# A change to a kernel

A Trainium2 kernel in Tile. Each change is traced through the code before it is run; then its result is given, and at the end why.

## The inputs

From the reference program:

~~~python
D_MODEL = 1024
BATCH = 1
SEQ = 256
DEPTH = 2
N_MIXERS = 2
HEAD_DIM = 64
N_HEADS = D_MODEL // HEAD_DIM
MIX_WIDTH = N_HEADS * HEAD_DIM
N_KV_A = max(1, N_HEADS // 8)
N_KV_B = max(1, N_HEADS // 4)
WINDOW = 128
MOBA_BLOCK = 256
MOBA_TOPK = 3
MOBA_Q_CHUNK = 16
ROPE_THETA = 10000.0
NORM_EPS = 1e-5
NEG = -1e30
N_LAYERS_A = (DEPTH + 1) // 2
N_LAYERS_B = DEPTH // 2
IN_A = 2 * MIX_WIDTH + 2 * N_KV_A * HEAD_DIM
IN_B = 2 * MIX_WIDTH + 2 * N_KV_B * HEAD_DIM
N_ATTN_HEADS = 8
N_KV_HEADS = 2
GQA_GROUP = N_ATTN_HEADS // N_KV_HEADS
ATTN_WIDTH = N_ATTN_HEADS * HEAD_DIM
KV_WIDTH = N_KV_HEADS * HEAD_DIM
ROPE_DIM = HEAD_DIM // 4
ROPE_THETA_2 = 500000.0
DILATED_PATTERNS = ((128, 1), (512, 4), (2048, 16))
ATTN_BLOCK = 128
SSM_HEAD_DIM = 64
SSM_HEADS = 16
SSM_INNER = SSM_HEADS * SSM_HEAD_DIM
SSM_GROUPS = 2
D_STATE = 128
CONV_WIDTH = 4
CHUNK = 128
CONV_CH = SSM_INNER + 2 * SSM_GROUPS * D_STATE
MIX_WIDTH_2 = ATTN_WIDTH + SSM_INNER
Q_END = ATTN_WIDTH
def setup_inputs(seed=0):
    out = dict(first_inputs(seed))
    for name, value in second_inputs(seed + 1).items():
        if name != "x":
            out[name + "_2"] = value
    return out
def setup_inputs(seed=0):
    import zlib
    import numpy as np
    out = dict(_drawn_inputs(seed))
    spreads = {}
    factors = {'norm_g': 4.859,
     'conv_b_2': 4.152,
     'ssm_norm_2': 2.849,
     'norm_ffn_2': 3.151,
     'final_norm_2': 2.86}
    for name, (base, spread) in spreads.items():
        noise = np.random.default_rng([zlib.crc32(name.encode()), seed]).standard_normal(out[name].shape)
        drawn = base * np.exp(spread * noise) if base else spread * noise
        out[name] = __import__('jax').numpy.asarray(drawn.astype(out[name].dtype))
    for name, factor in factors.items():
        out[name] = (out[name] * factor).astype(out[name].dtype)
    return out
~~~

## The kernel

This version passes the check below. Parts that the changes do not touch are left out, as marked.

~~~python
import math
from contextlib import ExitStack
import numpy as np
import concourse.bacc as bacc
import concourse.bass as bass
import concourse.tile as tile
from concourse import mybir
from concourse.bass_utils import run_bass_kernel_spmd
F32 = mybir.dt.float32
F32R = mybir.dt.float32r
I32 = mybir.dt.int32
AF = mybir.ActivationFunctionType
OP = mybir.AluOpType
P = 128
S = 256
# ... lines 16 to 27 left out
V_SN = V_FN + 8
V_DS = V_SN + 16
V_CB = V_DS + 16
V_CW = V_CB + 24
V_SK = V_CW + 96
V_DB = V_SK + 16
# ... lines 34 to 36 left out
C_L = C_ID + P
C_U = C_L + P
C_MA = C_U + P
C_MB = C_MA + 384
C_MD = C_MB + 384
C_T1 = C_MD + 384
C_IV = C_T1 + 4 * S
C_SG = C_IV + 1
# ... lines 45 to 50 stand in the diff
    def __getattr__(self, op):
        fn = getattr(self.real, op)
        if op == "dma_start":
            return fn
        def call(*args, **kw):
# ... lines 56 to 58 left out
class Engines:
    def __init__(self, build, nc):
        self.sync = nc.sync
        self.tensor = Engine(build, "PE", nc.tensor)
        self.vector = Engine(build, "DVE", nc.vector)
        self.scalar = Engine(build, "ACT", nc.scalar)
        self.gpsimd = Engine(build, "POOL", nc.gpsimd)
class Chain:
    def __init__(self, gen, ready):
        self.gen = gen
        self.ready = ready
        self.last = {}
class Timed(dict):
    def __init__(self, build):
        super().__init__()
        self.build = build
        self.at = {}
    def __setitem__(self, key, value):
        super().__setitem__(key, value)
# ... lines 78 to 89 stand in the diff
        self.nc = Engines(self, tc.nc)
        self.clk = dict(PE=0.0, DVE=0.0, ACT=0.0, POOL=0.0)
        self.cur = Chain(None, 0.0)
        self.cur.start = 0.0
        self.count = 0
        self.io = io
        self.n = 0
        self.phase = "i"
        def pool(name, bufs, **kw):
# ... lines 99 to 108 stand in the diff
        self.pp = pool("psum", 8, **psum)
# ... lines 110 to 115 stand in the diff
        self.dma_i = self.cast_i = self.cast_k = self.cast_slot = 0
        self.seg_i = self.seg_k = self.slot = 0
        self.dma_at = 1700.0
        self.units = {}
        self.bubbles = {}
    def name(self, s):
# ... lines 122 to 129 stand in the diff
    def small(self, n=2):
        return self.sp.tile([P, n], F32, tag=f"s{n}", name=self.name("s"), bufs=24)
    def bank(self, kind, shape):
        return self.pp.tile(list(shape), F32, tag="b", name=self.name("p"))
    def cost(self, eng, op, args, kw):
        out = kw.get("out", args[0] if args else None)
# ... lines 136 to 139 left out
        cols = sum(1 for x in aps if x is not out and len(x.shape) == 2 and x.shape[1] == 1 and n > 1)
        psum = any(bass.MemoryType.PSUM in str(getattr(getattr(x, "tensor", x), "space", "")) for x in aps)
        if eng == "PE":
# ... lines 143 to 150 left out
        if eng == "ACT":
            acc = "accum_out" in kw
            return (52.0 if psum else 93.0) + 0.833 * n + 93.0 * cols
# ... lines 154 to 158 left out
    def account(self, eng, op, args, kw):
# ... lines 160 to 162 left out
        end = start + self.cost(eng, op, args, kw)
        self.clk[eng] = end
        self.count += 1
        c.last[eng] = end + self.HOP
# ... lines 167 to 181 left out
    def take(self, kind):
        while self.bank_at(kind) is None or self.bank_at(kind) > self.clk["PE"]:
            yield "poll"
        self.grab(kind)
    def give(self, kind):
        self.banks.append(self.cur.ready)
        self.used[kind] -= 1
    def get(self, *keys):
        while not all(k in self.res for k in keys):
            yield "poll"
        self.cur.ready = max([self.cur.ready] + [self.res.at[k] for k in keys])
        if self.cur.ready > self.clk["PE"]:
            yield "wait"
    def step_sides(self):
        more = True
        nxt = []
        while more:
            more = False
            nxt = []
            for c in list(self.sides):
# ... lines 202 to 207 stand in the diff
                c.last = {}
                issued = self.count
                try:
                    r = next(c.gen)
                except StopIteration:
                    self.sides.remove(c)
                    r = "end"
# ... lines 215 to 217 left out
        return min(nxt) if nxt else None
    def seg(self, key, w, unit, k0, k1, kt, xkey, done, mode="T", last=None):
        for a in range(k0, k1, 8):
            self.plan.append(dict(key=key, w=w, unit=unit, k0=a, k1=min(a + 8, k1), kt=kt, xkey=xkey, done=done,
                                  mode=mode, phase=self.phase))
    def feed_dma(self, cut=1):
        s = self.plan[self.dma_i]
        before = self.cur
        n = s["k1"] - s["k0"]
        if "raw" not in s:
            s["raw"] = self.wraw.tile([P, n, S], F32, tag="raw", name=self.name("raw"))
# ... lines 229 to 234 left out
        else:
            self.load(s["raw"][:, a:a + m, :], s["w"][s["unit"], :, s["k0"] + a:s["k0"] + a + m, :], 1024 * m)
# ... lines 237 to 240 left out
        self.dma_i += 1
    def feed(self):
        nc = self.nc
        while self.dma_i < len(self.plan) and self.dma_i - self.cast_i < self.RAW:
# ... lines 245 to 259 stand in the diff
            self.cur.start = at
            nc.scalar.activation(hi, raw, AF.Copy)
            nc.vector.tensor_sub(lo, raw, hi.bitcast(F32))
            for i in range(n):
                s["parts"][k + i] = (hi[:, i, :], lo[:, i, :], self.cur.ready)
            self.cast_k += n
            self.cast_slot += n
            if s["k0"] + self.cast_k == s["k1"]:
                self.cast_i += 1
                self.cast_k = 0
    def slot_ready(self):
        s = self.plan[self.seg_i]
        k = s["k0"] + self.seg_k
        if (s["xkey"], k) not in self.x or k not in s.get("parts", ()):
            return None
        t = max(self.x.at[s["xkey"], k], s["parts"][k][2])
# ... lines 276 to 281 left out
    def emit_slot(self):
# ... lines 283 to 285 left out
        k = s["k0"] + self.seg_k
        kt = s["kt"]
        hi, lo, at = s["parts"].pop(k)
        self.cur = Chain(None, at)
        self.cur.start = at
        xh, xl = self.x[s["xkey"], k]
        if k == 0:
            self.grab("mm")
            self.units[s["key"]] = self.bank("mm", (16, S) if s["mode"] == "dt" else (P, 2, S))
        ps = self.units[s["key"]]
        for m in range(1 if s["mode"] == "dt" else 2):
            c = slice(m * P, (m + 1) * P)
            if s["mode"] == "T":
                trio = ((hi[:, c], xh), (hi[:, c], xl), (lo[:, c], xh))
            elif s["mode"] == "dt":
                trio = ((hi, xh), (hi, xl), (lo, xh))
            else:
                trio = ((xh[:, c], hi), (xl[:, c], hi), (xh[:, c], lo))
            out = ps if s["mode"] == "dt" else ps[:, m, :]
            for i, (a, b) in enumerate(trio):
                nc.tensor.matmul(out, a, b, start=(k == 0 and m == 0 and i == 0), stop=(k == kt - 1 and i == 2),
# ... lines 307 to 312 stand in the diff
        if k == kt - 1:
            self.go(s["done"](ps))
    def run_plan(self):
        while self.seg_i < len(self.plan) or self.sides:
            self.feed()
            nxt = self.step_sides()
            now = self.clk["PE"]
# ... lines 320 to 325 left out
            key = self.plan[self.seg_i]["key"] if self.seg_i < len(self.plan) else "end"
            later = [x for x in self.banks if x > now]
            later += [x for x in (t, nxt) if x is not None and x > now]
            assert later, (key, self.used, self.banks, len(self.sides))
            self.clk["PE"] = min(later)
            self.bubbles[key] = self.bubbles.get(key, 0.0) + self.clk["PE"] - now
    def setup(self):
        nc, io = self.nc, self.io
        self.cst = self.cp.tile([P, NCST], F32, name="cst")
        self.vec = self.cp.tile([P, NV], F32, name="vec")
        self.ident = self.cst[:, C_ID:C_ID + P]
        self.t1 = self.cst[:, C_T1:C_T1 + 4 * S].rearrange("p (t s) -> p t s", s=S)
# ... lines 338 to 357 left out
    def v(self, off, i):
        return self.vec[:, off + i:off + i + 1]
    def rotary_tables(self):
# ... lines 361 to 367 left out
        nc.vector.tensor_scalar(ang, ang, self.cst[:, C_IV:C_IV + 1], None, op0=OP.mult)
# ... lines 369 to 374 left out
        for quarter, shift in ((0.25, math.pi / 2), (0.0, 0.0)):
            kk = self.f((P, S), n="kk")
            nc.vector.tensor_scalar(kk, ang, float(np.float32(1.0 / TWO_PI)), quarter, op0=OP.mult, op1=OP.add)
            nc.vector.tensor_scalar(kk, kk, MAGIC, None, op0=OP.add)
            nc.vector.tensor_scalar(kk, kk, MAGIC, None, op0=OP.subtract)
            yield 1
            rr = self.f((P, S), n="rr")
            nc.vector.scalar_tensor_tensor(rr, kk, -c1, ang, op0=OP.mult, op1=OP.add)
            nc.vector.scalar_tensor_tensor(rr, kk, -c2, rr, op0=OP.mult, op1=OP.add)
            yield 1
            nc.vector.scalar_tensor_tensor(rr, kk, -c3, rr, op0=OP.mult, op1=OP.add)
            if shift:
                nc.vector.tensor_scalar(rr, rr, float(np.float32(shift)), None, op0=OP.add)
            nc.vector.tensor_scalar(rr, rr, lim, -lim, op0=OP.min, op1=OP.max)
            rs.append(rr)
            yield 1
        for i in range(2):
            nc.scalar.activation(self.t2[:, 2 + i, :], rs[i], AF.Sin)
# ... lines 393 to 398 stand in the diff
        xh, xl = self.xr(), self.xr()
        g = self.vec if g is None else g
        gi = [g[:, off + 2 * u + i:off + 2 * u + i + 1] for i in range(2)]
        for i in range(2):
            nc.scalar.activation(xh[:, i, :], h[:, i, :], AF.Copy, scale=gi[i])
        yield 1
        for i in range(2):
            nc.vector.scalar_tensor_tensor(xl[:, i, :], h[:, i, :], gi[i], xh[:, i, :].bitcast(F32),
                                           op0=OP.mult, op1=OP.subtract)
            self.x[key, 2 * u + i] = (xh[:, i, :], xl[:, i, :])
    def columns(self, accs, ns):
        nc = self.nc
        sms = []
        for acc in accs:
# ... lines 413 to 418 stand in the diff
        for j, sm in enumerate(sms):
# ... lines 420 to 425 stand in the diff
        if len(accs) == 2:
            t2 = self.small()
            nc.vector.tensor_scalar(t2, ps[:, 2:4], 1.0 / ns, None, op0=OP.mult)
        t = self.small()
        nc.vector.tensor_scalar(t, ps[:, 0:2], 1.0 / ns, EPS, op0=OP.mult, op1=OP.add)
        self.give("tr")
        rc = self.small()
        nc.gpsimd.tensor_tensor(rc, t, self.mhalf, op=OP.pow)
        cols.append(rc)
        if t2 is not None:
# ... lines 436 to 438 left out
            nc.vector.tensor_scalar(t2, t2, EPS, None, op0=OP.add)
            r2 = self.small()
            nc.gpsimd.tensor_tensor(r2, t2, self.mhalf, op=OP.pow)
# ... lines 442 to 444 left out
            cols.append(rr)
        return cols
    def rows(self, rc, key, half=True):
        nc = self.nc
        yield from self.take("tr")
        pr = self.bank("tr", (P, S))
        for b in range(2):
            nc.tensor.matmul(pr[:, b * P:(b + 1) * P], rc[:, b:b + 1].to_broadcast([P, P]), self.ident,
                             start=True, stop=True)
        yield 1
        row = self.f((P, S), n="row")
        nc.vector.tensor_copy(row, pr)
        if half:
            rh = self.f((P, S), n="rowh")
# ... lines 459 to 472 stand in the diff
        if self.clk["ACT"] <= self.clk["DVE"] + 100.0:
            self.nc.scalar.activation(out, src, AF.Copy, scale=scale)
        else:
            self.nc.vector.tensor_scalar(out, src, scale, None, op0=OP.mult)
    def both(self, row):
        return row[:, None, :].to_broadcast([P, 2, S])
    def tables(self, base, row, key):
        nc = self.nc
        for i, n in ((1, "tk"), (0, "tq")):
# ... lines 482 to 487 stand in the diff
        rot, a = self.f((P, nt, S), n="rot"), self.f((P, nt, S), n="rope")
        c = tab[:, 0:1, :].to_broadcast([P, nt, S])
        s = tab[:, 1:2, :].to_broadcast([P, nt, S])
        nc.vector.stream_shuffle(rot, ps, mask)
        yield 1
        nc.vector.tensor_mul(a, ps, c)
        if give:
            self.give("mm")
        yield 1
# ... lines 497 to 502 stand in the diff
        vt = self.f((P, S), n="vt")
        nc.vector.tensor_mul(vt, ps, row)
        yield 1
        yield from self.take("tr")
# ... lines 507 to 512 stand in the diff
        self.give("tr")
        self.res[key] = vk
    def kv_unit(self, key, base, mask):
        def done(ps):
            yield 1
            yield from self.get(("tk", key))
            row = self.res["row", key]
            yield from self.rope(ps[:, 0:1, :], 1, self.res["tk", key], mask, ("k", key), give=False)
            yield from self.v_tokens(ps[:, 1, :], row, ("v", key))
            self.give("mm")
        return done
    def q_unit(self, key, u, mask):
        def done(ps):
            yield 1
            yield from self.get(("tq", key))
            yield from self.rope(ps, 2, self.res["tq", key], mask, ("q", key, u))
        return done
    def gate_unit(self, key, u):
        def done(ps):
            nc = self.nc
            yield 1
            yield from self.get(("rowh", key))
            zh, t = self.f(n="zh"), self.f(n="gt")
            nc.vector.tensor_mul(zh, ps, self.both(self.res["rowh", key]))
            self.give("mm")
            yield self.LAG
# ... lines 539 to 552 stand in the diff
        parts = ((0, slice(0, 128)), (1, slice(128, 384)))
        for i, c in parts:
            nc.vector.tensor_tensor_reduce(
                out=sm[:, c], in0=sc[:, c], in1=self.cst[:, mask + c.start:mask + c.stop], scale=1.0,
                scalar=(BIG if sink is None else self.nsk[:, sink:sink + 1]),
                op0=OP.add, op1=OP.min, accum_out=mn[:, i:i + 1])
        self.give("sc")
        yield self.LAG
        for i, c in parts:
            nc.scalar.activation(pe[:, c], sm[:, c], AF.Exp, bias=mn[:, i:i + 1], scale=-1.0,
                                 accum_out=sums[:, i:i + 1])
# ... lines 564 to 569 stand in the diff
        inv = self.small()
        nc.vector.reciprocal(inv, sums)
        for i, c in parts:
            self.scaled(pe[:, c], pe[:, c], inv[:, i:i + 1])
        yield self.LAG
        yield from self.take("tr")
        tr = self.bank("tr", (P, 384))
# ... lines 577 to 582 stand in the diff
        self.give("tr")
        self.res["pt", key] = pt
    def attention(self, key, units, kname, vcols, mask, sinks, finish):
        nc = self.nc
        for u in range(units):
            yield from self.get(("q", key, u), ("k", key), ("v", key))
            q = self.res["q", key, u]
            for j in range(2):
# ... lines 591 to 597 stand in the diff
    def pv(self, key, u, j, vcols, finish):
        nc = self.nc
        yield from self.get(*[("pt", (key, u, j, hf)) for hf in range(2)])
        if j == 0:
            yield from self.take("pv")
            self.res["po", key, u] = self.bank("pv", (P, 2, S))
        else:
            yield from self.get(("po", key, u))
        yield 1
        po = self.res["po", key, u]
        for b in range(2):
            c, d = ((slice(0, 256), slice(0, 256)), (slice(128, 256), slice(256, 384)))[b]
            for hf in range(2):
# ... lines 611 to 616 stand in the diff
    def split(self, o, key, u):
        nc = self.nc
        oh, ol = self.r(), self.r()
# ... lines 620 to 625 stand in the diff
        def finish(u, po):
# ... lines 627 to 632 stand in the diff
        return finish
    def out_unit(self, key, u, hkey, hnext, scale, final=False):
        def done(ps):
            nc = self.nc
            yield 1
            yield from self.get(("h", hkey, u))
            hn = self.hp.tile([P, 2, S], F32, tag="h", name=self.name("h"))
            nc.vector.tensor_add(hn, ps, self.res["h", hkey, u])
            self.give("mm")
            self.res["h", hnext, u] = hn
            yield 1
            if u == 3:
                self.go(self.squares(hn, hnext, u))
            if scale is not None:
                self.go(self.split_scaled(hn, u=u, key=hnext, **scale(u)))
            if u < 3:
                self.go(self.squares(hn, hnext, u))
        return done
    def squares(self, h, key, u):
        nc = self.nc
        kinds = ("sq", "sg") if key == "m0" else ("sq",)
        sqs = []
        for kind in kinds:
# ... lines 656 to 658 left out
            else:
                for i in range(2):
                    nc.scalar.activation(sq[:, i, :], h[:, i, :], AF.Square, scale=self.v(V_FG, 2 * u + i))
            sqs.append(sq)
        yield 1
        for kind, sq in zip(kinds, sqs):
# ... lines 665 to 678 stand in the diff
        def unit(i, done, mode="T"):
            self.seg(("a", i), w, i, 0, KT, KT, "a", done, mode)
        unit(0, self.kv_unit("a", self.t1, mask))
        unit(1, self.q_unit("a", 0, mask))
        unit(2, self.q_unit("a", 1, mask))
        unit(5, self.gate_unit("a", 0))
        unit(3, self.q_unit("a", 2, mask))
        unit(6, self.gate_unit("a", 1))
        unit(4, self.q_unit("a", 3, mask))
        unit(7, self.gate_unit("a", 2))
        unit(8, self.gate_unit("a", 3))
        def side():
            yield from self.get(("row", "a"), "t1")
            yield from self.tables(self.t1, self.res["row", "a"], "a")
            yield from self.get(("v", "a"), ("k", "a"))
            k, v = self.res["k", "a"], self.res["v", "a"]
            yield from self.attention("a", 4, lambda u: k[:, 0, :], lambda u, b, hf: v[:, b, 64 * hf:64 * hf + 64],
                                      C_MA, lambda u, j, hf: 2 * u + j + 8 * hf, self.gated_finish("a", "ao"))
        self.go(side())
    def v_unit_tok(self, key):
        def done(ps):
            yield 1
            yield from self.get(("rc", key))
            rc = self.res["rc", key]
            vt = self.f(n="vt")
# ... lines 704 to 709 stand in the diff
        def done(ps):
            yield 1
            yield from self.get(("tk", key))
            yield from self.rope(ps, 2, self.res["tk", key], mask, ("k", key))
        return done
    def plan_b(self):
        w = self.io["wb"]
        mask = [(i + 16) % 32 for i in range(32)]
        def unit(i, done, mode="T"):
            self.seg(("b", i), w, i, 0, KT, KT, "b", done, mode)
        unit(0, self.k_unit("b", mask))
        unit(1, self.v_unit_tok("b"), "tok")
        unit(2, self.q_unit("b", 0, mask))
        unit(3, self.q_unit("b", 1, mask))
        unit(6, self.gate_unit("b", 0))
        unit(4, self.q_unit("b", 2, mask))
        unit(7, self.gate_unit("b", 1))
        unit(5, self.q_unit("b", 3, mask))
        unit(8, self.gate_unit("b", 2))
        unit(9, self.gate_unit("b", 3))
        def side():
            yield from self.get(("row", "b"))
            yield from self.tables(self.t1, self.res["row", "b"], "b")
            yield from self.get(("v", "b"), ("k", "b"))
# ... lines 734 to 740 left out
    def conv_unit(self, l, t0, key):
        def done(ps):
            nc = self.nc
            mk = f"m{l}"
            yield 1
            yield from self.get(("row", mk))
            up = self.up.tile([P, 2, S + 4], F32, tag="u", name=self.name("u"))
            nc.gpsimd.memset(up[:, :, 0:3], 0.0)
            nc.vector.tensor_mul(up[:, :, 3:3 + S], ps, self.both(self.res["row", mk]))
            self.give("mm")
            yield self.LAG
# ... lines 752 to 755 left out
            for i in range(2):
                b = self.vec2[:, l * 12 + t0 + i:l * 12 + t0 + i + 1]
                nc.scalar.activation(acc[:, i, :], up[:, i, 3:3 + S], AF.Identity, bias=b, scale=wc(i, 3))
            yield self.LAG
            for j in range(3):
                for i in range(2):
                    nc.vector.scalar_tensor_tensor(acc[:, i, :], up[:, i, j:j + S], wc(i, j), acc[:, i, :],
                                                   op0=OP.mult, op1=OP.add)
                yield 1
            t = self.f(n="xs")
            yield 1
# ... lines 767 to 772 stand in the diff
        return self.sp.tile([P, 2, 16], F32, tag="t32", name=self.name("t"), bufs=12)
    def dt_unit(self, l):
        def done(ps):
            nc = self.nc
            mk = f"m{l}"
            yield 1
            dT = self.sp.tile([16, S], F32, tag="dT", name=self.name("dT"), bufs=1)
            nc.scalar.activation(dT, ps, AF.Copy)
            self.give("mm")
            yield 1
            yield from self.take("tr")
            tr = self.bank("tr", (P, 2, 16))
            for b in range(2):
                nc.tensor.transpose(tr[:, b, :], dT[:, b * P:(b + 1) * P], self.ident[0:16, 0:16])
            yield 1
            yield from self.get(("rc", mk))
            rc = self.res["rc", mk]
            d = self.t3()
            bias = self.vec[:, V_DB + 16 * l:V_DB + 16 * l + 16]
            for b in range(2):
                nc.vector.scalar_tensor_tensor(d[:, b, :], tr[:, b, :], rc[:, b:b + 1], bias, op0=OP.mult, op1=OP.add)
            self.give("tr")
            yield 1
            e = self.t3()
# ... lines 797 to 806 left out
            nc.vector.tensor_scalar(s, w2, 2.0 / 15, 2.0 / 13, op0=OP.mult, op1=OP.add)
            for c in (11, 9, 7, 5, 3, 1):
                nc.vector.tensor_mul(s, s, w2)
                yield 1
                nc.vector.tensor_scalar(s, s, 2.0 / c, None, op0=OP.add)
# ... lines 812 to 814 left out
            dt, a = self.t3(), self.t3()
            nc.vector.scalar_tensor_tensor(dt, d, 0.0, s, op0=OP.max, op1=OP.add)
            yield 1
            for b in range(2):
                nc.vector.scalar_tensor_tensor(a[:, b, :], dt[:, b, :], -1.0, self.ea[:, 16 * l:16 * l + 16],
                                               op0=OP.mult, op1=OP.mult)
            self.res["dt", l] = dt
            yield 1
            yield from self.take("tr")
            ps2 = self.bank("tr", (P, 3, 16))
            for c in range(2):
                nc.tensor.matmul(ps2[:, c, :], self.cst[:, C_U:C_U + P], a[:, c, :], start=True, stop=True,
                                 skip_group_check=True)
# ... lines 828 to 899 stand in the diff
        for c in range(2):
            for i in range(2):
                nc.tensor.transpose(tr[:, c, i, :], xu[:, i, c * P:(c + 1) * P], self.ident)
        yield 1
        g = self.f((P, 2, 4, 64), n="xg")
        for c in range(2):
            nc.vector.tensor_mul(g[:, c, :, :], tr[:, c, :, :].rearrange("p i (h d) -> p (i h) d", d=64),
# ... lines 907 to 929 stand in the diff
        for j in range(2):
            for part in range(3):
# ... lines 932 to 950 stand in the diff
        self.res["y", l, u] = (y, sq)
        if u % 2 == 0:
            return
# ... lines 954 to 959 stand in the diff
            yield 1
            y = self.res["y", l, v][0]
            for i in range(2):
# ... lines 963 to 968 stand in the diff
        mask = [i + 8 if i < 8 else (i - 8 if i < 16 else i) for i in range(32)]
        def unit(i, done):
            self.seg((mk, i), w, i, 0, KT, KT, mk, done)
        unit(0, self.kv_unit(mk, None, mask))
        unit(1, self.q_unit(mk, 0, mask))
        unit(2, self.q_unit(mk, 1, mask))
        self.seg((mk, "dt"), self.io["wdt"][l], 0, 0, KT, KT, mk, self.dt_unit(l), "dt")
        unit(3, self.conv_unit(l, 8, ("B", l)))
        unit(4, self.conv_unit(l, 10, ("C", l)))
        unit(5, self.conv_unit(l, 0, ("xs", l, 0)))
        unit(6, self.conv_unit(l, 2, ("xs", l, 1)))
        unit(9, self.gate_unit(mk, 0))
        unit(7, self.conv_unit(l, 4, ("xs", l, 2)))
        unit(10, self.gate_unit(mk, 1))
        unit(8, self.conv_unit(l, 6, ("xs", l, 3)))
        unit(11, self.gate_unit(mk, 2))
        unit(12, self.gate_unit(mk, 3))
        def finish(u, po):
            o = self.f(n="o")
            self.nc.scalar.activation(o, po, AF.Copy)
            self.give("pv")
            yield self.LAG
# ... lines 991 to 1000 left out
        def residual():
            yield from self.get(("row", (mk, "first")), *[("h", mk, u) for u in range(4)])
            rf = self.res["row", (mk, "first")]
            for u in range(4):
                t = self.hp.tile([P, 2, S], F32, tag="h", name=self.name("h"))
                for i in range(2):
                    self.nc.vector.scalar_tensor_tensor(t[:, i, :], self.res["h", mk, u][:, i, :],
                                                        self.v(V_FG, 2 * u + i), rf, op0=OP.mult, op1=OP.mult)
# ... lines 1009 to 1019 left out
    def up_unit(self, l, u):
        def done(ps):
            nc = self.nc
            fk, ok = f"f{l}", f"fo{l}"
            yield 1
            yield from self.get(("row", fk))
            t = self.f(n="up")
            nc.vector.tensor_mul(t, ps, self.both(self.res["row", fk]))
            self.give("mm")
# ... lines 1029 to 1034 stand in the diff
    def plan_f(self, l):
        fk = f"f{l}"
        for u in range(KF // 2):
            self.seg((fk, "g", u), self.io["wg"][l], u, 0, KT, KT, fk, self.gate_unit(fk, u))
            self.seg((fk, "u", u), self.io["wu"][l], u, 0, KT, KT, fk, self.up_unit(l, u))
    def final(self):
        nc = self.nc
        yield from self.get(("row", "end"))
        row = self.res["row", "end"]
        for u in range(4):
            t = self.f(n="fin")
            for i in range(2):
                nc.vector.scalar_tensor_tensor(t[:, i, :], self.res["h", "end", u][:, i, :],
                                               self.v(V_FN, 2 * u + i), row, op0=OP.mult, op1=OP.mult)
            nc.sync.dma_start(out=self.io["out"][:, 2 * u:2 * u + 2, :], in_=t)
    def load(self, out, src, n):
        self.nc.sync.dma_start(out=out, in_=src)
        self.dma_at = max(self.dma_at, self.clk["PE"] + 1600.0) + 0.355 * n + 30.0
# ... lines 1053 to 1082 left out
    def run(self):
# ... lines 1084 to 1095 left out
        for l in range(2):
# ... lines 1097 to 1104 left out
            nxt = "m1" if l == 0 else "end"
# ... lines 1106 to 1117 left out
def _constants():
# ... lines 1119 to 1130 left out
    mult = ((d >= 0) & (d <= 128)).astype(int) + ((d >= 0) & (d % 4 == 0)) + ((d >= 0) & (d % 16 == 0))
# ... lines 1132 to 1148 left out
def _pack(a):
# ... lines 1150 to 1168 left out
    rows = _head_cols(0, pd) + list(range(512, 1536))
# ... lines 1170 to 1209 left out
~~~

## The check

Each version is built for the chip and then run in the instruction-level simulator with its race detector on. The run must end, and the outputs must be finite and agree with the reference within bounds. A version can fail by a data race, a semaphore race, a deadlock, NaN or inf, wrong values, a read of memory that it has not written, or a refusal by the build. The simulator fills memory that was never written with NaN and refuses most reads of bytes that still belong to an earlier tile. Tile gives a tile its slot at its first write; tiles of one tag take their slots in the order in which the code first writes them, while other ready work may be reordered; a deadlock over slots is found when the kernel is built. The race detector takes semaphore waits and drains, with what follows from them, as order. Queue order serves between TensorE's matmuls and transposes, except in the row-tile case below; on another engine it does not order a compute instruction's write after an earlier compute instruction's read, whatever the distance. It also counts as data races, when nothing orders them, two engines on one PSUM bank and 32-partition quadrant, reads included; two matmuls from different row tiles of one tiling mode into one bank and quadrant; and two Pool instructions in which different Q7 cores both read or both write the same 16 partitions, the cores being counted from each operand's start partition. A wait on an engine's compute instruction covers its earlier compute instructions. Most reads of SBUF or PSUM bytes last written under another tensor's name are refused, padding included.

## Change 1, to the kernel above

~~~diff
--- before.py
+++ after.py
@@ -45,6 +45,7 @@
 NCST = C_SG + 1
 TWO_PI = 2.0 * math.pi
 MAGIC = 12582912.0
+PHASES = ["a", "b", "m0", "f0", "m1", "f1", "end"]
 class Engine:
     def __init__(self, build, name, real):
         self.build, self.ename, self.real = build, name, real
@@ -78,12 +79,16 @@
         self.at[key] = self.build.cur.ready
 class Build:
     LAG = 1
-    LEAD = 22
+    LEAD = 60
+    WMIN = 12
+    SPARE = 10
     RAW = 3
-    PAGES = 36
-    HOP = 200.0
+    PAGES = 64
+    LIMIT = 1e9
+    URGENT = 4
+    HOP = 100.0
     AHEAD = 700.0
-    HEAD = 2000.0
+    HEAD = 2400.0
     CAPS = dict(mm=5, sc=3, tr=3, pv=2)
     def __init__(self, ctx, tc, io):
         self.tc = tc
@@ -99,10 +104,9 @@
             return ctx.enter_context(tc.tile_pool(name=name, bufs=bufs, **kw))
         self.cp = pool("const", 1)
         self.wraw = pool("wraw", self.RAW)
-        self.wp = pool("w", self.LEAD + 4)
         self.fp = pool("f", self.PAGES)
         self.xp = pool("x", 8)
-        self.up = pool("u", 3)
+        self.up = pool("u", 2)
         self.hp = pool("h", 6)
         self.sp = pool("s", 8)
         psum = dict(space=bass.MemoryType.PSUM)
@@ -110,6 +114,8 @@
         self.banks = [0.0] * 8
         self.used = dict(mm=0, sc=0, tr=0, pv=0)
         self.sides = []
+        self.live = self.wlive = self.most = 0
+        self.kept = {}
         self.x = Timed(self)
         self.res = Timed(self)
         self.plan = []
@@ -122,8 +128,14 @@
         self.n += 1
         return f"{self.phase}__{s}{self.n}"
     def f(self, shape=(P, 2, S), n="f"):
+        self.live += 1
+        self.most = max(self.most, self.live)
         return self.fp.tile(list(shape), F32, tag="f", name=self.name(n))
+    def drop(self, n=1):
+        self.live -= n
     def r(self, shape=(P, 2, S)):
+        self.live += 1
+        self.most = max(self.most, self.live)
         return self.fp.tile(list(shape), F32R, tag="f", name=self.name("r"))
     def xr(self, shape=(P, 2, S)):
         return self.xp.tile(list(shape), F32R, tag="x", name=self.name("x"))
@@ -202,6 +214,9 @@
                 if c.ready > self.clk["PE"]:
                     nxt.append(c.ready)
                     continue
+                busy = max(self.clk["DVE"], self.clk["ACT"]) - self.LIMIT
+                if busy > self.clk["PE"]:
+                    return min(nxt + [busy + 1.0])
                 before = self.cur
                 self.cur = c
                 c.start = c.ready
@@ -245,15 +260,18 @@
             self.feed_dma()
         while self.cast_i < self.dma_i and self.cast_slot < self.slot + self.LEAD:
             now = self.clk["PE"]
-            urgent = self.cast_slot < self.slot + 3
+            urgent = self.cast_slot < self.slot + self.URGENT
             if not urgent and max(self.clk["DVE"], self.clk["ACT"]) > now + self.AHEAD:
                 return
             s = self.plan[self.cast_i]
             k = s["k0"] + self.cast_k
             n = min(2, s["k1"] - k)
             c = 16 if s["mode"] == "dt" else S
-            hi = self.wp.tile([P, n, c], F32R, tag="w", name=self.name("hi"))
-            lo = self.wp.tile([P, n, c], F32R, tag="w", name=self.name("lo"))
+            if self.wlive >= self.WMIN and self.wlive + self.live + self.SPARE > self.PAGES:
+                return
+            self.wlive += 2
+            hi = self.fp.tile([P, n, c], F32R, tag="f", name=self.name("hi"))
+            lo = self.fp.tile([P, n, c], F32R, tag="f", name=self.name("lo"))
             raw = s["raw"][:, self.cast_k:self.cast_k + n, 0:c]
             at = s["at"][self.cast_k + n - 1]
             self.cur = Chain(None, at)
@@ -307,6 +325,10 @@
                                  skip_group_check=True)
         self.seg_k += 1
         self.slot += 1
+        if (k - s["k0"]) % 2 == 1 or k + 1 == s["k1"]:
+            self.wlive -= 2
+            if s["unit"] == 3 and s["key"][0] == s["xkey"]:
+                self.drop(2)
         if s["k0"] + self.seg_k == s["k1"]:
             self.seg_i += 1
             self.seg_k = 0
@@ -393,6 +415,7 @@
         yield 4
         nc.vector.tensor_scalar(self.t2[:, 3, :], self.t2[:, 3, :], self.cst[:, C_SG:C_SG + 1], None, op0=OP.mult)
         nc.vector.tensor_scalar(self.t2[:, 0:2, :], self.t2[:, 2:4, :], -0.125, None, op0=OP.mult)
+        self.drop(5)
         self.res["t2"] = True
     def split_scaled(self, h, off, u, key, g=None):
         nc = self.nc
@@ -413,6 +436,7 @@
             sm = self.f((P, S), n="sm")
             nc.vector.tensor_add(sm, acc[:, 0, :], acc[:, 1, :])
             sms.append(sm)
+            self.drop()
         yield 1
         yield from self.take("tr")
         ps = self.bank("tr", (P, 4))
@@ -420,6 +444,7 @@
             for b in range(2):
                 nc.tensor.matmul(ps[:, 2 * j + b:2 * j + b + 1], sm[:, b * P:(b + 1) * P], self.ones[:, 0:1],
                                  start=True, stop=True, skip_group_check=True)
+            self.drop()
         yield 1
         cols = []
         t2 = None
@@ -459,14 +484,22 @@
             nc.vector.tensor_scalar(rh, pr, HALF, None, op0=OP.mult)
             self.res["rowh", key] = rh
         self.give("tr")
+        if key in PHASES:
+            i = PHASES.index(key)
+            if i:
+                self.drop(self.kept.pop(PHASES[i - 1], 0))
+        self.keep(key, 2 if half else 1)
         self.res["row", key] = row
         self.res["rc", key] = rc
+    def keep(self, key, n=1):
+        self.kept[key] = self.kept.get(key, 0) + n
     def norm(self, accs, key, n=D, half=True):
         cols = yield from self.columns(accs, n)
         yield 2
         if len(cols) == 2:
             yield from self.rows(cols[1], key)
             yield from self.rows(cols[0], (key, "first"), half=False)
+            self.keep(key, 1)
         else:
             yield from self.rows(cols[0], key, half)
     def scaled(self, out, src, scale):
@@ -482,6 +515,7 @@
             t = self.f(n=n)
             nc.vector.tensor_mul(t, base[:, 2 * i:2 * i + 2, :], self.both(row))
             self.res[n, key] = t
+            self.keep(key)
             yield 1
     def rope(self, ps, nt, tab, mask, key, give=True):
         nc = self.nc
@@ -497,6 +531,9 @@
         nc.vector.tensor_mul(rot, rot, s)
         yield 1
         nc.vector.tensor_add(a, a, rot)
+        self.drop()
+        if key[0] == "k":
+            self.keep(key[1])
         self.res[key] = a
     def v_tokens(self, ps, row, key):
         nc = self.nc
@@ -507,6 +544,8 @@
         tr = self.bank("tr", (P, 2, P))
         for b in range(2):
             nc.tensor.transpose(tr[:, b, :], vt[:, b * P:(b + 1) * P], self.ident)
+        self.drop()
+        self.keep(key[1])
         yield 1
         vk = self.f((P, 2, P), n="vk")
         nc.scalar.activation(vk, tr, AF.Copy)
@@ -539,14 +578,17 @@
             nc.scalar.activation(t, zh, AF.Tanh)
             yield self.LAG
             nc.vector.scalar_tensor_tensor(t, t, 1.0, zh, op0=OP.add, op1=OP.mult)
+            self.drop()
             self.res["z", key, u] = t
         return done
-    def head(self, q, k, rows, mask, sink, key):
+    def head(self, q, k, rows, mask, sink, key, last):
         nc = self.nc
         yield from self.take("sc")
         sc = self.bank("sc", (P, 384))
         nc.tensor.matmul(sc[:, 0:128], q[rows, 0:128], k[rows, 0:128], start=True, stop=True)
         nc.tensor.matmul(sc[:, 128:384], q[rows, 128:256], k[rows, 0:256], start=True, stop=True)
+        if last:
+            self.drop()
         yield 1
         sm, pe = self.f((P, 384), n="sm"), self.f((P, 384), n="pe")
         mn, sums = self.small(), self.small()
@@ -564,6 +606,7 @@
         if sink is not None:
             es = self.small()
             nc.scalar.activation(es, mn, AF.Exp, bias=self.vec[:, V_SK + sink:V_SK + sink + 1], scale=1.0)
+        self.drop()
         yield self.LAG
         if sink is not None:
             nc.vector.tensor_add(sums, sums, es)
@@ -577,6 +620,7 @@
         for i in range(3):
             c = slice(i * P, (i + 1) * P)
             nc.tensor.transpose(tr[:, c], pe[:, c], self.ident)
+        self.drop()
         yield 1
         pt = self.f((P, 384), n="pt")
         nc.scalar.activation(pt, tr, AF.Copy)
@@ -591,7 +635,7 @@
                 for hf in range(2):
                     rows = slice(64 * hf, 64 * hf + 64)
                     self.go(self.head(q[:, j, :], kname(u), rows, mask, None if sinks is None else sinks(u, j, hf),
-                                      (key, u, j, hf)))
+                                      (key, u, j, hf), j == 1 and hf == 1))
                     self.cur.ready = max(self.cur.ready, self.clk["PE"]) + self.HEAD
                     yield "wait"
                 self.go(self.pv(key, u, j, vcols, finish))
@@ -611,6 +655,7 @@
                 pt = self.res["pt", (key, u, j, hf)]
                 nc.tensor.matmul(po[64 * hf:64 * hf + 64, j, c], vcols(u, b, hf), pt[:, d], start=b == 0, stop=b == 1,
                                  skip_group_check=True)
+        self.drop(2)
         if j == 1:
             yield 1
             yield from finish(u, po)
@@ -620,6 +665,7 @@
         nc.scalar.activation(oh, o, AF.Copy)
         yield self.LAG
         nc.vector.tensor_sub(ol, o, oh.bitcast(F32))
+        self.drop()
         for i in range(2):
             self.x[key, 2 * u + i] = (oh[:, i, :], ol[:, i, :])
     def gated_finish(self, key, okey):
@@ -627,6 +673,7 @@
             yield from self.get(("z", key, u))
             o = self.f(n="o")
             self.nc.vector.tensor_mul(o, po, self.res["z", key, u])
+            self.drop()
             self.give("pv")
             yield self.LAG
             yield from self.split(o, okey, u)
@@ -665,14 +712,16 @@
             if u:
                 yield from self.get((kind, key, u - 1))
                 nc.vector.tensor_add(sq, sq, self.res[kind, key, u - 1])
+                self.drop()
             self.res[kind, key, u] = sq
         if u == 3:
             yield from self.norm([self.res[kind, key, 3] for kind in kinds], key)
     def plan_out(self, key, w, kt, cut, hkey, hnext, scale):
-        for u in range(4):
+        for u in range(3):
             self.seg((key, u), w, u, 0, cut, kt, key, None)
-        for u in range(4):
+        for u in range(3):
             self.seg((key, u), w, u, cut, kt, kt, key, self.out_unit(key, u, hkey, hnext, scale))
+        self.seg((key, 3), w, 3, 0, kt, kt, key, self.out_unit(key, 3, hkey, hnext, scale))
     def plan_a(self):
         w = self.io["wa"]
         mask = [(i + 16) % 32 for i in range(32)]
@@ -704,6 +753,7 @@
             for b in range(2):
                 self.nc.scalar.activation(vt[:, b, :], ps[:, b, :], AF.Copy, scale=rc[:, b:b + 1])
             self.give("mm")
+            self.keep(key)
             self.res["v", key] = vt
         return done
     def k_unit(self, key, mask):
@@ -767,6 +817,9 @@
             nc.scalar.activation(t, acc, AF.Tanh)
             yield self.LAG
             nc.vector.scalar_tensor_tensor(t, t, 1.0, acc, op0=OP.add, op1=OP.mult)
+            self.drop()
+            if key[0] != "xs":
+                self.keep(mk)
             self.res[key] = t
         return done
     def t3(self):
@@ -828,72 +881,65 @@
             nc.tensor.matmul(ps2[:, 2, :], self.cst[:, C_L:C_L + P], a[:, 0, :], start=True, stop=True,
                              skip_group_check=True)
             yield 1
-            ncs = self.t3()
-            nc.vector.tensor_scalar(ncs, ps2[:, 0:2, :], -1.0, None, op0=OP.mult)
-            dec = self.sp.tile([P, 16], F32, tag="dec", name=self.name("dec"), bufs=2)
-            nc.scalar.activation(dec, ps2[:, 2, :], AF.Exp)
+            bias = self.sp.tile([P, 3, 16], F32, tag="bias", name=self.name("bias"), bufs=2)
+            nc.vector.tensor_scalar(bias[:, 0:2, :], ps2[:, 0:2, :], -1.0, None, op0=OP.mult)
+            nc.vector.tensor_copy(bias[:, 2, :], ps2[:, 2, :])
             self.give("tr")
-            self.res["a", l] = (a, ncs, dec)
+            self.res["a", l] = (a, bias)
         return done
     def cb_chain(self, l):
         nc = self.nc
         yield from self.get(("B", l), ("C", l))
         bt, ct = self.res["B", l], self.res["C", l]
-        yield 1
-        yield from self.take("tr")
-        tr = self.bank("tr", (P, 2, P))
-        for g in range(2):
-            nc.tensor.transpose(tr[:, g, :], bt[:, g, 0:P], self.ident)
-        yield from self.take("sc")
-        cbp = self.bank("sc", (P, 4, P))
-        for c in range(2):
+        for key, r, c in (("cb0", slice(0, P), slice(0, S)), ("cb1", slice(P, S), slice(P, S))):
+            yield from self.take("sc")
+            n = c.stop - c.start
+            ps = self.bank("sc", (P, 2, n))
             for g in range(2):
-                cols = slice(c * P, (c + 1) * P)
-                nc.tensor.matmul(cbp[:, 2 * c + g, :], bt[:, g, cols], ct[:, g, cols], start=True, stop=True,
-                                 skip_group_check=True)
-        yield 1
-        bk = self.f((P, 2, P), n="bk")
-        nc.scalar.activation(bk, tr, AF.Copy)
-        self.give("tr")
-        cb = self.f((P, 4, P), n="cb")
-        nc.vector.tensor_mul(cb, cbp, self.cst[:, None, C_U:C_U + P].to_broadcast([P, 4, P]))
-        self.give("sc")
-        self.res["bk", l] = bk
-        self.res["cb", l] = cb
+                nc.tensor.matmul(ps[:, g, :], bt[:, g, r], ct[:, g, c], start=True, stop=True, skip_group_check=True)
+            yield 1
+            cb = self.f((P, 2, n), n="cb")
+            self.keep(f"m{l}")
+            nc.scalar.activation(cb, ps, AF.Copy)
+            self.give("sc")
+            self.res[key, l] = cb
     def decay(self, l, u, c):
         nc = self.nc
-        yield from self.get(("a", l), ("cb", l))
-        a, ncs, _ = self.res["a", l]
+        yield from self.get(("a", l))
+        if u:
+            yield from self.get(("xs", l, u - 1))
+        a, bias = self.res["a", l]
         g = u // 2
         yield from self.take("sc")
         ps = self.bank("sc", (P, 4, P))
         for h in range(4):
             nc.tensor.matmul(ps[:, h, :], a[:, c, 4 * u + h:4 * u + h + 1].to_broadcast([P, P]),
                              self.cst[:, C_U:C_U + P], start=h == 0, stop=True, skip_group_check=True)
+        ms = []
         if c == 1:
             yield 1
-            ce = self.f((P, 4, P), n="ce")
-            nc.scalar.activation(ce, ps, AF.Exp)
+            m = self.f((P, 4, P), n="m")
+            for h in range(4):
+                nc.scalar.activation(m[:, h, :], ps[:, h, :], AF.Exp, bias=bias[:, 2, 4 * u + h:4 * u + h + 1])
+            ms.append((m, ("cb0", l), slice(P, S), 2))
             yield 1
         nc.tensor.matmul(ps, self.identr, self.negr[:, None, :].to_broadcast([P, 4, P]), start=False, stop=True,
                          skip_group_check=True)
         yield 1
         m = self.f((P, 4, P), n="m")
         for h in range(4):
-            nc.scalar.activation(m[:, h, :], ps[:, h, :], AF.Exp, bias=ncs[:, c, 4 * u + h:4 * u + h + 1])
+            nc.scalar.activation(m[:, h, :], ps[:, h, :], AF.Exp, bias=bias[:, c, 4 * u + h:4 * u + h + 1])
+        ms.append((m, (f"cb{c}", l), slice(0, P), c))
         self.give("sc")
-        yield self.LAG
-        cb = self.res["cb", l]
-        nc.vector.tensor_mul(m, m, cb[:, 2 * c + g:2 * c + g + 1, :].to_broadcast([P, 4, P]))
-        if c == 1:
-            yield 1
-            nc.vector.tensor_mul(ce, ce, self.res["C", l][:, g:g + 1, P:S].to_broadcast([P, 4, P]))
-            self.res["ce", l, u] = ce
-        self.res["m", l, u, c] = m
+        for m, k, cols, i in ms:
+            yield from self.get(k)
+            yield self.LAG
+            nc.vector.tensor_mul(m, m, self.res[k][:, g:g + 1, cols].to_broadcast([P, 4, P]))
+            self.res["m", l, u, i] = m
     def state_inputs(self, l, u):
         nc = self.nc
-        yield from self.get(("xs", l, u), ("dt", l), ("bk", l), ("a", l))
-        xu, dt, dec = self.res["xs", l, u], self.res["dt", l], self.res["a", l][2]
+        yield from self.get(("xs", l, u), ("dt", l))
+        xu, dt = self.res["xs", l, u], self.res["dt", l]
         yield 1
         yield from self.take("tr")
         tr = self.bank("tr", (P, 2, 2, P))
@@ -907,23 +953,15 @@
                                  dt[:, c, 4 * u:4 * u + 4].unsqueeze(2).to_broadcast([P, 4, 64]))
         self.give("tr")
         self.res["xg", l, u] = g
-        xd = self.f((P, 4, 64), n="xd")
-        nc.vector.tensor_mul(xd, g[:, 0, :, :], dec[:, 4 * u:4 * u + 4].unsqueeze(2).to_broadcast([P, 4, 64]))
-        yield 1
-        yield from self.take("sc")
-        ps = self.bank("sc", (P, 4, 64))
-        nc.tensor.matmul(ps, self.res["bk", l][:, u // 2, :], xd, start=True, stop=True)
-        yield 1
-        s = self.f((P, 4, 64), n="st")
-        nc.scalar.activation(s, ps, AF.Copy)
-        self.give("sc")
-        self.res["st", l, u] = s
+        for i in range(2):
+            self.scaled(xu[:, i, :], xu[:, i, :], self.v(V_DS, 8 * l + 2 * u + i))
+        self.res["xd", l, u] = xu
     def scan_out(self, l, u):
         nc = self.nc
         mk, ok = f"m{l}", f"mo{l}"
-        yield from self.get(("m", l, u, 0), ("m", l, u, 1), ("ce", l, u), ("xg", l, u), ("st", l, u))
-        xg, st, ce = self.res["xg", l, u], self.res["st", l, u], self.res["ce", l, u]
-        ms = [self.res["m", l, u, c] for c in range(2)]
+        yield from self.get(*[("m", l, u, i) for i in range(3)], ("xg", l, u))
+        xg = self.res["xg", l, u]
+        ms = [self.res["m", l, u, i] for i in range(3)]
         yield 1
         yield from self.take("pv")
         po = self.bank("pv", (P, 2, S))
@@ -932,19 +970,21 @@
                 for h in (2 * j, 2 * j + 1):
                     o = po[64 * (h % 2):64 * (h % 2) + 64, j, :]
                     args = ((o[:, 0:P], xg[:, 0, h, :], ms[0][:, h, :], True, True),
-                            (o[:, P:S], xg[:, 1, h, :], ms[1][:, h, :], True, False),
-                            (o[:, P:S], st[:, h, :], ce[:, h, :], False, True))[part]
+                            (o[:, P:S], xg[:, 0, h, :], ms[2][:, h, :], True, False),
+                            (o[:, P:S], xg[:, 1, h, :], ms[1][:, h, :], False, True))[part]
                     nc.tensor.matmul(*args[:3], start=args[3], stop=args[4], skip_group_check=True)
-            yield 1
-        y = self.f(n="y")
-        xs = self.res["xs", l, u]
-        for i in range(2):
-            nc.vector.scalar_tensor_tensor(y[:, i, :], xs[:, i, :], self.v(V_DS, 8 * l + 2 * u + i),
-                                           po[:, i, :], op0=OP.mult, op1=OP.add)
+            if j == 0:
+                yield 1
+        self.drop(4)
+        yield from self.get(("xd", l, u))
+        yield 1
+        y = self.res["xd", l, u]
+        nc.vector.tensor_add(y, po, y)
         self.give("pv")
         yield from self.get(("z", mk, u))
         yield 1
         nc.vector.tensor_mul(y, y, self.res["z", mk, u])
+        self.drop()
         yield self.LAG
         sq = self.f(n="sq")
         nc.scalar.activation(sq, y, AF.Square)
@@ -954,6 +994,7 @@
         yield self.LAG
         yield from self.get(("y", l, u - 1))
         nc.vector.tensor_add(sq, sq, self.res["y", l, u - 1][1])
+        self.drop()
         yield from self.norm([sq], ("g", l, u // 2), 512, half=False)
         rw = self.res["row", ("g", l, u // 2)]
         for v in (u - 1, u):
@@ -963,6 +1004,7 @@
                 nc.vector.scalar_tensor_tensor(y[:, i, :], y[:, i, :], self.v(V_SN, 8 * l + 2 * v + i), rw,
                                                op0=OP.mult, op1=OP.mult)
             self.go(self.split(y, ok, 2 + v))
+        self.drop(self.kept.pop(("g", l, u // 2)))
     def plan_m(self, l):
         w = self.io["w2"][l]
         mk, ok = f"m{l}", f"mo{l}"
@@ -1029,6 +1071,7 @@
             yield 1
             yield from self.get(("z", fk, u))
             nc.vector.tensor_mul(t, t, self.res["z", fk, u])
+            self.drop()
             yield self.LAG
             yield from self.split(t, ok, u)
         return done
~~~

### Trace

1. Hunks in order.
- `PHASES`, `WMIN`, `SPARE`, `LIMIT`, `URGENT`, `HOP`, `HEAD`: host scheduling constants; `LEAD` 22→60, `PAGES` 36→64.
- Pool `wp` (26 slots, tag "w") removed; `up` 3→2 slots.
- `live`, `wlive`, `kept`, `drop`, `keep`: host counters through most hunks.
- `step_sides`: a `busy` return.
- `feed`: `hi`/`lo` move to `fp`, tag "f", behind a counter test.
- `head`: argument `last`.
- `plan_out`: unit 3 runs whole after units 0–2.
- `dt_unit`: `ncs`, `dec` replaced by `bias` [P,3,16], read from `ps2`.
- `cb_chain`: `cb0` [P,2,256], `cb1` [P,2,128], mask `C_U` removed.
- `decay`: new wait on `xs`, third matrix `m` index 2.
- `state_inputs`: state matmul removed, `xu` scaled in place.
- `scan_out`: new `args`, `y` aliases `xu`.

2. SBUF space. Tag "f" slots are sized by [P,2,256] or [P,4,128] fp32, 2048 bytes; `hi` [P,2,256] is the same. Before: 36+26 = 62 slots, 126,976 bytes, plus 3 `up` slots of 2×260×4 = 2080 bytes. After: 64 slots, 131,072 bytes, plus 2 `up` slots. The change is +4096 −2080. Tag "bias" adds 2×192 bytes and "dec" goes. Net growth is about 2.3 KiB. Pools: f 128 KiB, wraw 3×8 KiB = 24, x 16, h 12, u about 4, giving 184 KiB. `cst` is roughly 2,560 columns, 10 KiB. The rest of `setup` is left out, so the total cannot be formed against the roughly 208 KiB usable.

3. `LIMIT = 1e9` makes `busy` far below `clk["PE"]`, which starts at 0.0 and only rises. That return is never taken.

4. Can the host planner stall, tripping `assert later`? `feed` returns only when `wlive >= 12`. `wlive` rises by 2 per cast of a k-pair and falls by 2 when `(k - s["k0"]) % 2 == 1 or k + 1 == s["k1"]`, the same pairing as `n = min(2, s["k1"] - k)`. Casts follow plan order, so with `wlive >= 12` the six oldest unconsumed pairs are already cast and the current slot has its `parts`. The counter cannot starve `emit_slot`. `self.kept.pop(("g", l, u // 2))` finds its key, since `rows` calls `self.keep(key, 1)` inside the `norm` just above.

5. Slot deadlock on tag "f"? Counting is checked for drift downward, which would overcommit. `head`: +sm, +pe, +pt; drops for sm and pe; `pv` drops 2 pt per j; q dropped once by `last`. `rope`: +2, −1. `scan_out`: `drop(4)` covers three m and xg, one drop for z, one for the sq pair, one in `columns` for the summed sq and one for sm; `split` drops y, which is the conv `t`. `emit_slot` drops oh/ol per pair only in unit 3 of `plan_out`, where `key[0] == xkey`; `plan_a` has `("a", 3)` with xkey "a", and `plan_f`, `plan_b`, `plan_m` need the same test. For `("a", i)`, `s["key"][0]` is "a" and equals xkey "a", so unit 3 of plans a, b and m also drops 2 per pair: 4 pairs, 8 drops, although those x tiles come from `xr()` in pool "x" and never raised `live`. `plan_f` keys are `(fk, "g", 3)` and `(fk, "u", 3)` with xkey fk: 16 spurious drops per layer.

6. Running that drift: after a −8, b −16, m0 −24, f0 −40, m1 −48, f1 −64. `live` goes far under the truth. The guard `wlive + live + 10 > 64` weakens, and the other bound is `cast_slot < slot + 60`: 60 k-slots are 30 pairs, 60 tiles of 64. Opposing drift is small: `final` tiles come last, and `rotary_tables` drops 5 for ang, two kk and two rr. Some allocations are left out, which could offset a few.

7. With real numbers in m1 (drift −40 at entry, −48 after unit 3): the guard stops weights at wlive > 54 − live_counted. With true live L of about 30 (tables, rows, k, v, q, B, C, cb, xs, z, m), counted is negative and wlive may reach 60. Total in code order is about 90 tiles against 64 slots. Already in m0 (−16, then −24) wlive + L can reach 54 + 24 = 78. Casting is throttled by `AHEAD` only when DVE or ACT runs 700 ns ahead of the modelled PE. A pair costs PE 12 matmuls, against one ACT and one DVE op of 512 elements, so casting outruns consumption and the lead fills.

8. Does overcommit deadlock? Tiles of one tag are first written in code order, and each needs a free slot. In phase f1, with drift −48 to −64, 60 weight tiles can be held. Their release needs matmuls of later units, each needing a PSUM bank of 8. Banks are released by `gate_unit` and `up_unit` reads, whose outputs `zh`, `t` are tag "f". Persisting tiles include row, rowh, and oh/ol of "fo", two per u, which live until unit 3 of "fo". With oh/ol accumulating plus 60 weights, more than 64 are needed. The oldest weight pair frees on its matmuls if its bank is open, so progress continues within a unit; one unit frees 8 slots. Those freed slots go, in code order, to further `hi`/`lo` written between, keeping the excess constant. Near the end of f1, weights for "fo" are cast ahead; their matmuls need oh/ol of later u, written later in code. With about 20 oh/ol held and up to 60 such weights first written earlier, the last `split` tiles find no slot, and the weights cannot free: a cycle. In f0 the drift of −40 already allows wlive + L up to 94. KF is left out; unit completion and bank release in f0 still need new "f" tiles queued behind over-cast weights.

9. Remaining places. In `dt_unit` both `ps2` readers are now DVE. `decay` c=1: ACT reads `ps`, then the mask matmul writes it; Tile tracks that dependency. `bias[:,2]` is the exponent that formerly made `dec`, so m2 = exp(cs_j + tail_i) × `cb0[:, g, P:S]`, equal to the old state path. Diagonal masking now rests on `negr` alone, whose value is left out. `xu` is scaled after its transposes read it. In `scan_out`, `start=True` on part 1 clears bits only after part 0 has finished; heads use separate quadrants.

10. Weighing. The arithmetic and PSUM changes close. The spurious `self.drop(2)` follows from printed lines; whether it turns into a slot cycle depends on planner timing, partly left out, and the planner's model runs PE-bound with lead filling. A slot deadlock is found at build, ahead of any value fault. SBUF overflow is a lesser possibility. The forecast is a deadlock on tag "f".

Verdict before the run: it deadlocks (chance of passing: 36 in 100).

### Result

The version deadlocked.

~~~text
DeadlockException: Deadlock detected!
Tile fo0__up1463_6941 (needed by I-6942, InstTensorTensor from kernel.py::58) is waiting for a slot of tag 'f' of pool 'f' (bufs=64); all of that tag's slots are held by f0__gt1452_6870, f0__hi1398_6571, f0__hi1403_6593, f0__hi1405_6610, f0__hi1407_6626, f0__hi1410_6643, f0__hi1414_6664, f0__hi1418_6684, f0__hi1420_6700, f0__hi1423_6717, f0__hi1428_6739, f0__hi1430_6756, f0__hi1432_6772, f0__hi1436_6791, f0__hi1439_6810, f0__hi1443_6830, f0__hi1445_6846, f0__hi1449_6865, f0__hi1453_6885, f0__hi1455_6902, f0__hi1457_6918, f0__lo1399_6572, f0__lo1404_6594, f0__lo1406_6611, f0__lo1408_6627, f0__l [cut]
Tile fo0__raw1470_6986 (needed by I-6987, InstDMACopy from kernel.py::1094) is waiting for a slot of tag 'raw' of pool 'wraw' (bufs=3); all of that tag's slots are held by f0__raw1434_6782, f0__raw1447_6856, f0__raw1459_6928.
If the tiles on a line above must be live at the same time, raise bufs= for their tag or give some of them another tag.
  line 1248, in kernel: with tile.TileContext(nc) as tc:
~~~

## Trying a fix

Steps 5 to 8 hold: "f0__hi1398" to "f0__hi1457" are 20 weight halves, so with their "lo" halves likely 40 of 64 "f" slots, while "fo0__up1463" finds none. The list is cut. The drop must serve output projections only; their keys are outside PHASES.

~~~diff
--- before.py
+++ after.py
@@ -328,5 +328,5 @@
         if (k - s["k0"]) % 2 == 1 or k + 1 == s["k1"]:
             self.wlive -= 2
-            if s["unit"] == 3 and s["key"][0] == s["xkey"]:
+            if s["unit"] == 3 and s["key"][0] == s["xkey"] and s["xkey"] not in PHASES:
                 self.drop(2)
         if s["k0"] + self.seg_k == s["k1"]:
~~~

Input projections read tiles of pool "x", so `live` no longer loses 8 in a, b, m0 and m1 or 16 in f0 and f1. Casting above `WMIN` then stops at 54 counted tiles plus one pair. The remaining risks are a burst of more than eight side tiles in m0 or m1, a left-out allocation that is not counted, and a value fault behind the deadlock. The other printed counts balance, so passing is more likely than not. Chance of passing: 74 in 100.

The patched version passed the check.

The patched version passed; it was not run on a chip. The patch cures the miscount and adds no dependency of its own; the guard only stops the prefetch sooner, at times while some of its spare pages are still free. "Steps 5 to 8 hold" is too wide: step 5's "only in unit 3 of `plan_out`" and step 8's blocked "last `split` tiles" are false. The losses of 8 and 16 guess at the left-out `KT`. `f` and `r` still allocate untested, so `SPARE` is proven for this configuration alone.

## Why change 1 failed

A decrement may discount only tiles that its counter counted. Tiles of one tag are first written in code order, so a guard that reads `live` too low lets prefetched weights take slots that earlier-needed work still has to write. Before the change those weights had the pool `wp` to themselves, and no page counter guarded them. The test against `PHASES` leaves the discount to the `oh` and `ol` tiles that `r` counted.

On a chip. The build stops while the instructions are being ordered, so no program exists and nothing reaches a chip.

The trace in hindsight. The forecast was right. Step 5 decided it with the spurious `self.drop(2)`; the drifts of step 6 hold given KT = 8, which is left out. Step 5's "only in unit 3 of `plan_out`" is false, as the same step shows. Step 8 placed the cycle "Near the end of f1" with "the last `split` tiles" blocked; it came at the end of f0, and the blocked tile is an `up` tile, which its `split` needs. Its "about 20 oh/ol" and step 7's "about 30" were guesses. Step 7's 78 and step 8's 94 are each one pair too low as limits, since the guard still casts a pair at a counted total of 54. Step 4's "`feed` returns only when `wlive >= 12`" is false, since `feed` also returns under `AHEAD` when the cast is not urgent; its conclusion about the counter stands. Step 2's net growth is 4096 − 2080 + 384 − 128 = 2272 bytes, about 2.2 KiB and not 2.3. The result settles step 10's doubt about planner timing; the patched version's pass clears SBUF space and the arithmetic in the simulator.

To carry over. When prefetched tiles move into a shared pool tag behind a host-side page counter, test each decrement's condition against every key that can reach it, and confirm that the tiles it discounts were counted at allocation.
